# A change to a kernel

A Trainium2 kernel in raw Bass. Each change is traced through the code before it is run; then its result is given, and at the end why.

## The inputs

From the reference program:

~~~python
D_MODEL = 2048
BATCH = 1
SEQ = 256
DEPTH = 1
MEM_LEN = 256
EPS = 1e-6
DN_HEADS = 8
DN_DK = 128
DN_DV = 128
DN_CONV = 4
DN_CHUNK = 64
SWA_HEADS = 8
SWA_KV_HEADS = 2
SWA_DH = 64
WINDOW = 128
SB_HEADS = 4
SB_DH = 128
SB_BLOCK = 128
X_HEADS = 4
X_DH = 128
D_FF = 4096
FFN_CONV = 3
N_BRANCH = 3
DN_QK_WIDTH = DN_HEADS * DN_DK
DN_WIDTH = DN_HEADS * DN_DV
SWA_WIDTH = SWA_HEADS * SWA_DH
SWA_KV_WIDTH = SWA_KV_HEADS * SWA_DH
SB_WIDTH = SB_HEADS * SB_DH
X_WIDTH = X_HEADS * X_DH
IN_SIZES = (2 * DN_QK_WIDTH + DN_WIDTH, DN_WIDTH, DN_HEADS, DN_HEADS, SWA_WIDTH, 2 * SWA_KV_WIDTH, 3 * SB_WIDTH, N_BRANCH * D_MODEL)
IN_COLS = sum(IN_SIZES)
N_MIXERS = 3
N_HEADS = 16
HEAD_DIM = D_MODEL // N_HEADS
D_FF_2 = 4 * D_MODEL
CONV_WIDTH = 31
MOBA_BLOCK = 256
MOBA_TOPK = 3
MOBA_Q_CHUNK = 16
FOX_Q_BLOCK = 128
NORM_EPS = 1e-6
NEG_INF = -1e30
LAYER_MIXERS = tuple(i % N_MIXERS for i in range(DEPTH))
N_CONV = LAYER_MIXERS.count(0)
N_MOBA = LAYER_MIXERS.count(1)
def setup_inputs(seed=0):
    out = dict(first_inputs(seed))
    for name, value in second_inputs(seed + 1).items():
        if name != "x":
            out[name + "_2"] = value
    return out
def setup_inputs(seed=0):
    import zlib
    import numpy as np
    out = dict(_drawn_inputs(seed))
    spreads = {}
    factors = {'norm_mix': 3.388,
     'dn_norm': 8.0,
     'swa_sinks': 29.897,
     'norm_xattn': 8.0,
     'norm_mem': 8.0,
     'norm_ffn': 3.843,
     'norm1_g_2': 4.765,
     'norm2_g_2': 3.184,
     'conv_b_in_2': 4.668,
     'conv_ln_g_2': 4.112,
     'conv_ln_b_2': 4.734,
     'conv_b_out_2': 3.021,
     'conv_dw_b_2': 7.448}
    for name, (base, spread) in spreads.items():
        noise = np.random.default_rng([zlib.crc32(name.encode()), seed]).standard_normal(out[name].shape)
        drawn = base * np.exp(spread * noise) if base else spread * noise
        out[name] = jnp.asarray(drawn.astype(out[name].dtype))
    for name, factor in factors.items():
        out[name] = (out[name] * factor).astype(out[name].dtype)
    return out
~~~

## The kernel

This version passes the check below. Parts that the changes do not touch are left out, as marked.

~~~python
from contextlib import ExitStack, contextmanager
import concourse.bass as bass
from concourse import mybir
ALU = mybir.AluOpType
ACT = mybir.ActivationFunctionType
F32 = mybir.dt.float32
F32R = mybir.dt.float32r
AX_X = mybir.AxisListType.X
P = 128
T = 256
TT = T // P
D = 2048
KT = D // P
CH = 512
# ... lines 15 to 26 left out
MLP = 8192
# ... lines 28 to 36 left out
MOD = 6 * D
MOD_W = 1536
MOD_B = MOD_W // P
MOD_G = MOD // MOD_W
def at(base, *loops):
    for register, step in loops:
# ... lines 43 to 48 left out
    def lay(self, name, sizes, times=1):
# ... lines 50 to 52 left out
    def spot(self, name, c, *loops):
        u, ch, sizes = self.start[name]
        return Spot(u + sum(sizes[:c]), ch + c, sizes[c], loops)
class Spot:
# ... lines 57 to 59 left out
        self.pair = chunk % 2
    def slot(self, k):
        return (self.unit + k) % SLOTS
    def units(self, k):
# ... lines 64 to 71 left out
    def step(self, ins):
        ins.then_inc(self.sem, 1)
        self.n += 1
        return self.n
    def wait(self, n=None):
# ... lines 77 to 86 left out
def build_program(nc, x, mem, w_in, dn_conv, dn_a_log, dn_dt_bias, dn_norm, norm_mix, swa_sinks, w_br_dn, w_br_swa,
# ... lines 88 to 109 left out
    MLP_Q = MLP // D
    MLP_U, MLP_C = 64, 8
    plan.unit += (MLP_Q - 1) * MLP_U
    plan.chunk += (MLP_Q - 1) * MLP_C
    spot = plan.spot
# ... lines 115 to 120 left out
    groups = [
# ... lines 122 to 136 left out
    with ExitStack() as ctx:
        def sb(name, shape, dt=F32, scope=ctx):
            return scope.enter_context(nc.sbuf_tensor(name, shape, dt))
        def sem(name):
            return ctx.enter_context(nc.semaphore(name))
# ... lines 142 to 145 left out
        x_hi = sb("x_hi", [P, KT, T], F32R)
        x_lo = sb("x_lo", [P, KT, T], F32R)
        y_hi = sb("y_hi", [P, KT, T], F32R)
        y_lo = sb("y_lo", [P, KT, T], F32R)
        ident = sb("ident", [P, P])
        ones = sb("ones", [P, P])
# ... lines 152 to 159 left out
        mod = sb("mod", [P, 6 * KT])
# ... lines 161 to 166 left out
        g_sum = sb("g_sum", [2 * DN_H, T])
        beta = sb("beta", [2 * DN_H, T])
        stat = sb("stat", [P, 8, 8])
        eps_col = sb("eps_col", [P, 1])
        with ExitStack() as s:
            rows_in = sb("rows_in", [P, len(groups), P], scope=s)
        with ExitStack() as s:
            norm_x = sb("norm_x", [P, TT, D], scope=s)
            norm_v = sb("norm_v", [P, 2, 2, T], scope=s)
        with ExitStack() as s:
            pad3 = sb("pad3", [P, GROUP, DN_TAPS - 1 + T], scope=s)
            qkv = sb("qkv", [P, 3 * GROUP, T], scope=s)
            z_t = sb("z_t", [P, GROUP, T], scope=s)
            work = sb("work", [P, 4, 1024], scope=s)
# ... lines 181 to 207 left out
        with ExitStack() as s:
            cr_k = sb("cr_k", [P, X_H, T], scope=s)
            cr_v = sb("cr_v", [P, TT, CH], scope=s)
            with ExitStack() as s1:
                norm_x2 = sb("norm_x2", [P, TT, D], scope=s1)
                norm_v2 = sb("norm_v2", [P, 2, 2, T], scope=s1)
                mem_in = sb("mem_in", [P, TT, D], scope=s1)
            with ExitStack() as s1:
                cr_q = sb("cr_q", [P, X_H, T], scope=s1)
                cr_s = sb("cr_s", [P, 8, T], scope=s1)
                cr_pt = sb("cr_pt", [P, 16, P], scope=s1)
                cr_o = sb("cr_o", [P, X_H, T], scope=s1)
            with ExitStack() as s1:
                pad2 = sb("pad2", [P, 4, FF_TAPS - 1 + T], scope=s1)
                ff_g = sb("ff_g", [P, 4, T], scope=s1)
# ... lines 223 to 232 stand in the diff
            with ExitStack() as s1:
                cv_a = sb("cv_a", [P, 4, T], scope=s1)
                cv_g = sb("cv_g", [P, 4, T], scope=s1)
                pad30 = sb("pad30", [P, 4, TAPS - 1 + T], scope=s1)
                cv = sb("cv", [P, KT, T], scope=s1)
                ln_m = sb("ln_m", [P, 2, T], scope=s1)
            with ExitStack() as s1:
                ml_r = sb("ml_r", [P, 4, T], scope=s1)
                ml_t = sb("ml_t", [P, TT, CH], scope=s1)
        sums = ctx.enter_context(nc.psum_tensor("sums", [P, 2, 2, CH], F32))
        small = ctx.enter_context(nc.psum_tensor("small", [P, 4, CH], F32))
        const_made = sem("const_made")
        const_ready = sem("const_ready")
        par_loaded = sem("par_loaded")
        vec_loaded = sem("vec_loaded")
        x_loaded = sem("x_loaded")
# ... lines 249 to 261 left out
        norm_squared = sem("norm_squared")
# ... lines 263 to 265 left out
        norm_turned = sem("norm_turned")
        norm_gained = sem("norm_gained")
        norm_split = sem("norm_split")
# ... lines 269 to 327 left out
        mod_kept = sem("mod_kept")
        final_ready = sem("final_ready")
        diag_made = sem("diag_made")
        diag_summed = sem("diag_summed")
        diag_kept = sem("diag_kept")
# ... lines 333 to 355 left out
        def load_chunk(sp, s, w, row, column, width=CH):
            n = UK * CH // width
            for k in range(s.size):
                src = unit_src(w, row + k * n * P, column, width)
                if s.unit + k >= SLOTS:
                    sp.wait_ge(lo_ready, s.units(k + 1 - SLOTS))
                sp.dma_start(raw[:, s.slot(k), :].rearrange("p (t n) -> p t n", n=width),
                             src).then_inc(raw_loaded[s.slot(k)], 16)
        def round_units(act, s, first, last):
            for k in range(first, last):
                act.wait_ge(raw_loaded[s.slot(k)], s.loads(k))
# ... lines 367 to 384 stand in the diff
                for t in range(n):
                    kt = k * n + t
                    end = kt == s.size * n - 1
                    for b in range(width // P) if turned else range(TT):
                        if turned:
                            o = sums[:, s.pair, b // 2, (b % 2) * T:(b % 2 + 1) * T]
                            wh, wl = hi[:, t, b * P:(b + 1) * P], lo[:, t, b * P:(b + 1) * P]
                            ah, al = a_hi[:, k0 + kt, :], a_lo[:, k0 + kt, :]
                            first = kt == 0 and b % 2 == 0
                            steps = [(wh, ah), (wh, al), (wl, ah)]
                        else:
                            o = sums[:, s.pair, b, 0:width]
                            ah, al = a_hi[:, k0 + kt, b * P:(b + 1) * P], a_lo[:, k0 + kt, b * P:(b + 1) * P]
                            first = kt == 0
                            steps = [(ah, hi[:, t, :]), (ah, lo[:, t, :]), (al, hi[:, t, :])]
                        for i, (l, r) in enumerate(steps):
                            mm = pe.matmul(o, l, r, start=first and i == 0, stop=end and i == 2, skip_group_check=True)
                mm.then_inc(unit_used, 1)
        def chunk_sums(s):
            return sums[:, s.pair, :, :].rearrange("p a n -> p (a n)").rearrange("p (b t) -> p b t", t=T)
        NG = KT // 2
        def rms_act(act, n, src, tmp):
            for t in range(TT):
                act.activation(tmp[:, t, :], src[:, t, :], ACT.Square,
                               accum_out=stat[:, 0, t:t + 1]).then_inc(norm_squared, 1)
            act.wait_ge(norm_mean, n + 1)
            act.activation(stat[:, 2, 0:TT], stat[:, 1, 0:TT], ACT.Sqrt).then_inc(norm_root, 1)
        def rms_dve(dve, own, n):
            dve.wait_ge(norm_squared, TT * (n + 1))
            dve.tensor_scalar(stat[:, 1, 0:TT], stat[:, 0, 0:TT], 1.0 / D, EPS, ALU.mult, ALU.add).then_inc(norm_mean, 1)
# ... lines 415 to 417 left out
        def norm_act(act, n, v, gain, shift=None):
            for g in range(NG):
                act.wait_ge(norm_turned, NG * n + g + 1)
                if g >= 2:
                    act.wait_ge(norm_split, NG * n + g - 1)
                for j in range(2):
                    kt = 2 * g + j
                    ps = small[:, g % 4, j * T:(j + 1) * T]
                    if shift is None:
                        ins = act.activation(v[:, g % 2, j, :], ps, ACT.Copy, scale=gain(kt))
                    else:
# ... lines 429 to 453 stand in the diff
        def soft_dve(dve, own, n, s_t, keys, sink, pt):
            own.step(dve.tensor_reduce(stat[:, 4, :], s_t[:, :, 0:keys], AX_X, ALU.max))
            own.wait()
            if sink is not None:
# ... lines 458 to 460 left out
            dve.tensor_tensor(s_t[:, :, 0:keys], s_t[:, :, 0:keys],
                              stat[:, 4, :].unsqueeze(2).to_broadcast([P, 8, keys]), ALU.subtract).then_inc(soft_max, 1)
# ... lines 463 to 471 left out
            dve.tensor_tensor(s_t[:, :, 0:keys], s_t[:, :, 0:keys],
                              stat[:, 7, :].unsqueeze(2).to_broadcast([P, 8, keys]), ALU.mult).then_inc(soft_prob, 1)
        def soft_act(act, n, s_t, keys, sink, pt, base):
# ... lines 475 to 479 left out
            for i in range(tiles // 4):
                act.wait_ge(soft_turned, base + i + 1)
                act.activation(pt[:, 4 * i:4 * i + 4, :].rearrange("p a b -> p (a b)"), small[:, i, :],
                               ACT.Copy).then_inc(soft_kept, 1)
# ... lines 484 to 497 left out
        def mod_unit(dve, m, kt, *loops):
            dve.wait_ge(mod_loaded[m % 2], at(16 * (m // 2 + 1), *[(r, 8 * n) for r, n in loops]))
            dve.wait_ge(mod_clear, at(m // 16 + 1, *[(r, n // 16) for r, n in loops]))
            if m > 0:
                dve.wait_ge(mod_used, at(m, *loops))
            c = cond[:, kt:kt + 1] if isinstance(kt, int) else cond[:, bass.ds(kt, 1)]
            dve.scalar_tensor_tensor(out=mod_acc[:, :], in0=mod_raw[:, m % 2, :], scalar=c, in1=mod_acc[:, :],
                                     op0=ALU.mult, op1=ALU.add).then_inc(mod_used, 1)
# ... lines 506 to 510 left out
        def mod_keep(dve, q, summed):
            dve.wait_ge(mod_summed, summed)
            dve.tensor_tensor(mod[:, bass.ds(q * MOD_B, MOD_B)], small[:, 3, 0:MOD_B],
                              parm_at("mod_b", q * MOD_B, MOD_B), ALU.add).then_inc(mod_kept, 1)
# ... lines 515 to 517 left out
        def multiply_kv(pe, s):
            pe.wait_ge(bank_read[s.pair], s.reads())
            width = 2 * P
            n = UK * CH // width
            for u in range(s.size):
                pe.wait_ge(lo_ready, s.units(u + 1))
                hi = w_hi[:, s.slot(u), :].rearrange("p (t n) -> p t n", n=width)
                lo = w_lo[:, s.slot(u), :].rearrange("p (t n) -> p t n", n=width)
                for t in range(n):
                    kt = u * n + t
                    end = kt == s.size * n - 1
# ... lines 529 to 533 left out
                    for b in range(TT):
                        c = slice(b * P, (b + 1) * P)
                        for i, (l, r) in enumerate(((x_hi[:, kt, c], wh), (x_hi[:, kt, c], wl), (x_lo[:, kt, c], wh))):
                            mm = pe.matmul(sums[:, s.pair, 1, c], l, r, start=kt == 0 and b == 0 and i == 0,
# ... lines 538 to 558 stand in the diff
        w_rn = work[:, 2:4, :].rearrange("p a n -> p (a n)")
        u0, nw = w_prod[:, 0:HP], w_prod[:, HP:]
# ... lines 561 to 569 left out
        def delta_act(act, own, g):
# ... lines 571 to 588 left out
            with act.Fori(0, LEVELS) as l:
                for c in range(TT):
                    act.wait_ge(sv_prod, l * 2 + (14 * g + c + 1))
                    act.activation(w_prod[:, c * HP:(c + 1) * HP], small[:, c, :], ACT.Copy).then_inc(sv_kept, 1)
            act.wait_ge(dn_step, 4 * g + 1)
            act.activation(u0, small[:, 0, :], ACT.Copy).then_inc(dn_step_kept, 1)
            act.wait_ge(dn_step, 4 * g + 2)
            act.activation(nw, small[:, 1, :], ACT.Copy, scale=-1.0).then_inc(dn_step_kept, 1)
# ... lines 597 to 605 left out
        def delta_dve(dve, own, g):
            dve.wait_ge(dn_rnorm, 2 * g + 1)
            qk = qkv[:, 0:8, :].rearrange("p a t -> p (a t)")
            dve.tensor_tensor(qk, qk, w_rn, ALU.mult).then_inc(dn_unit, 1)
            for x in (w_x, w_xt):
                dve.tensor_copy(x.rearrange("p (a b) -> p a b", b=P),
                                ident[:, :].unsqueeze(1).to_broadcast([P, 8, P])).then_inc(sv_done, 1)
# ... lines 613 to 627 left out
            dve.tensor_tensor(split_chunk(low_t[:, :, :]), split_chunk(low_t[:, :, :]), by_chunk(beta_b[:, :, :]),
                              ALU.mult).then_inc(dn_low, 1)
            dve.wait_ge(dn_qk, g + 1)
            dve.scalar_tensor_tensor(out=qk_t[:, :, :], in0=small[:, 0:2, :], scalar=DK ** -0.5, in1=decay[:, :, :],
                                     op0=ALU.mult, op1=ALU.mult).then_inc(dn_scores, 1)
# ... lines 633 to 757 left out
        def _(sp):
            for j, group in enumerate(groups):
                r = 0
# ... lines 761 to 767 stand in the diff
            sp.dma_start(a_log[0:DN_H, :], dn_a_log.rearrange("a n -> n a")).then_inc(vec_loaded, 16)
            load_chunk(sp, spot("ab", 0), w_in0, 0, C_AB, P)
            for g in range(2):
                for m in range(4):
                    load_chunk(sp, spot("delta", 4 * g + m), w_in0, 0, m * DN_W + g * CH)
# ... lines 773 to 776 left out
            with sp.Fori(0, 4) as i:
                L = (i, *MERGE_L)
# ... lines 779 to 790 left out
            with sp.Fori(0, 2) as f:
                L = (f, FFN_U, FFN_C)
# ... lines 793 to 804 left out
            with sp.Fori(0, MLP_Q) as q:
                L = (q, MLP_U, MLP_C)
# ... lines 807 to 812 left out
            for t in range(TT):
                sp.wait_ge(h_added, ADDED)
                sp.dma_start(out[0].rearrange("(t p) d -> t p d", p=P)[t], h[:, t, :]).then_inc(out_stored, 16)
            sp.wait_ge(out_stored, 16 * TT)
        @block.gpsimd
        def _(pool):
# ... lines 819 to 840 left out
            for l in range(LEVELS):
                half = 1 << l
# ... lines 843 to 853 left out
            def load_mod(q, kt, slot):
                row = kt * P if isinstance(kt, int) else bass.ds(kt * P, P)
                src = mod_w_2[0][row if not isinstance(row, int) else slice(row, row + P), bass.ds(q * MOD_W, MOD_W)]
                pool.dma_start(mod_raw[:, slot, :], src).then_inc(mod_loaded[slot], 16)
# ... lines 858 to 863 left out
            with pool.Fori(1, MOD_G) as q:
                with pool.Fori(0, KT // 2) as v:
                    for j in range(2):
                        pool.wait_ge(mod_used, at(j - 1, (q, KT), (v, 2)))
                        load_mod(q, v * 2 + j, j)
            pool.wait_ge(ff_split, 8)
            pool.wait_ge(mod_kept, MOD_G)
            pool.dma_start(final_b[:, :], norm_final.rearrange("(a n) -> a n", a=1).to_broadcast([P, D])).then_inc(wide_loaded, 16)
            pool.dma_start(bias_b[:, :], conv_b_out_2.to_broadcast([P, D])).then_inc(wide_loaded, 16)
        @block.scalar
        def _(act):
# ... lines 875 to 880 stand in the diff
                act.wait_ge(par_turned, j + 1)
                act.activation(par[:, col[group[0][0]]:col[group[0][0]] + n], small[:, j % 4, 0:n],
                               ACT.Copy).then_inc(par_kept, 1)
            act.wait_ge(par_kept, len(groups))
            act.activation(cond[:, :], parm("c", 0, KT), ACT.Silu).then_inc(cond_made, 1)
# ... lines 886 to 893 stand in the diff
            act.wait_ge(vec_loaded, 48)
            act.activation(a_exp[:, :], a_log[:, :], ACT.Exp)
            finished(s)
            act.activation(beta[:, :], sums[0:2 * DN_H, s.pair, 0, 0:T], ACT.Sigmoid)
            act.activation(work[0:2 * DN_H, 0, 0:T], sums[0:2 * DN_H, s.pair, 0, 0:T], ACT.Identity,
                           bias=dt_b[:, 0:1]).then_inc(bank_read[s.pair], 1)
# ... lines 900 to 902 left out
            act.activation(work[0:2 * DN_H, 1, 0:T], work[0:2 * DN_H, 1, 0:T], ACT.Ln, bias=1.0).then_inc(ab_log, 1)
            for g in range(2):
                for m in range(4):
# ... lines 906 to 908 left out
                    if m < 3:
                        if 3 * g + m:
                            act.wait_ge(tap_done, 4 * DN_TAPS * (3 * g + m))
                        act.activation(pad3[:, :, DN_TAPS - 1:], chunk_sums(s), ACT.Copy).then_inc(bank_read[s.pair], 1)
# ... lines 913 to 921 left out
            act.activation(win_q[:, :, :], chunk_sums(s), ACT.Copy, scale=WIN_DH ** -0.5).then_inc(bank_read[s.pair], 1)
# ... lines 923 to 926 left out
            act.activation(win_v[:, :, :].rearrange("p a b -> p (a b)"), sums[:, s.pair, 1, 0:T],
                           ACT.Copy).then_inc(bank_read[s.pair], 1)
            act.wait_ge(win_twice, 1)
            act.activation(win_k2[:, :, :], small[:, 0:2, 0:T], ACT.Copy).then_inc(win_twice_kept, 1)
            for n, (q, keys) in enumerate(((1, 2 * P), (0, P))):
                soft_act(act, n, soft_s, keys, sinks, soft_pt, 4 * n)
                act.wait_ge(heads_out, n + 1)
                act.activation(heads_o[:, :, q * P:(q + 1) * P], small[:, 0, :].rearrange("p (a b) -> p a b", b=P),
                               ACT.Copy).then_inc(heads_kept, 1)
            for m, (to, scale) in enumerate(((st_q, ST_DH ** -0.5), (st_k, 1.0))):
# ... lines 937 to 939 left out
                act.activation(to[:, :, :], chunk_sums(s), ACT.Copy, scale=scale).then_inc(bank_read[s.pair], 1)
# ... lines 941 to 943 left out
            act.activation(st_v[:, :, :], sums[:, s.pair, :, :], ACT.Copy).then_inc(bank_read[s.pair], 1)
# ... lines 945 to 947 left out
            act.activation(st_e[:, :, :], st_e[:, :, :], ACT.Ln, bias=1.0).then_inc(st_log, 1)
# ... lines 949 to 952 left out
            act.activation(heads_o[:, :, :], small[:, 0:2, :].rearrange("p a n -> p (a n)").rearrange("p (b t) -> p b t", t=T),
                           ACT.Copy).then_inc(heads_kept, 1)
            act.wait_ge(y_split, 4)
            with act.Fori(0, 4) as i:
                L = (i, *MERGE_L)
# ... lines 958 to 969 left out
            act.wait_ge(unit_used, spot("mem_kv", 0).unit)
# ... lines 971 to 977 left out
            act.activation(cr_k[:, :, :], chunk_sums(s), ACT.Copy).then_inc(bank_read[s.pair], 1)
# ... lines 979 to 981 left out
            act.activation(cr_v[:, :, :], sums[:, s.pair, :, :], ACT.Copy).then_inc(bank_read[s.pair], 1)
# ... lines 983 to 988 left out
            act.activation(cr_q[:, :, :], chunk_sums(s), ACT.Copy, scale=X_DH ** -0.5).then_inc(bank_read[s.pair], 1)
            soft_act(act, 2, cr_s, T, None, cr_pt, 6)
            act.wait_ge(heads_out, 4)
            act.activation(cr_o[:, :, :], small[:, 0:2, :].rearrange("p a n -> p (a n)").rearrange("p (b t) -> p b t", t=T),
                           ACT.Copy).then_inc(heads_kept, 1)
# ... lines 994 to 999 left out
            with act.Fori(0, 2) as f:
                L = (f, FFN_U, FFN_C)
                with act.Fori(0, 4) as i:
# ... lines 1003 to 1005 left out
                    act.activation(pad2[:, :, FF_TAPS - 1:], chunk_sums(s), ACT.Copy).then_inc(bank_read[s.pair], 1)
# ... lines 1007 to 1011 left out
                    act.activation(pad2[:, :, FF_TAPS - 1:], chunk_sums(s), ACT.Copy).then_inc(bank_read[s.pair], 1)
                with act.Fori(0, 2) as i:
                    for m in range(2):
                        s = spot("ffn_down", m, L, (i, 16, 2))
                        round_units(act, s, *ahead(s))
            L = (1, FFN_U, FFN_C)
# ... lines 1018 to 1027 stand in the diff
                finished(s)
                for b in range(4):
                    ins = act.activation(cv_a[:, b, :], chunk_sums(s)[:, b, :], ACT.Identity, bias=parm_at("b_in", i * 4 + b))
# ... lines 1031 to 1034 left out
                for b in range(4):
                    ins = act.activation(cv_g[:, b, :], chunk_sums(s)[:, b, :], ACT.Sigmoid,
                                         bias=parm_at("b_in", i * 4 + (KT + b)))
                ins.then_inc(bank_read[s.pair], 1)
            act.wait_ge(ln_sum, 1)
            act.activation(ln_m[:, 0, :], small[:, 0, 0:T], ACT.Copy, scale=1.0 / D).then_inc(ln_mean, 1)
# ... lines 1041 to 1054 left out
            with act.Fori(0, 2) as i:
                for m in range(2):
                    s = spot("conv_out", m, (i, 16, 2))
                    round_units(act, s, *ahead(s))
# ... lines 1059 to 1065 stand in the diff
                        s = spot("mlp_up", m, L, (i, 16, 2))
                        round_units(act, s, *ahead(s))
                        finished(s)
                        act.activation(ml_r[:, :, :], chunk_sums(s), ACT.Relu).then_inc(bank_read[s.pair], 1)
            def down(L, i, last):
                for m in range(2):
                    s = spot("mlp_down", m, L, (i, 16, 2))
                    round_units(act, s, *ahead(s, last and m == 1))
            with act.Fori(0, MLP_Q - 1) as q:
                L = (q, MLP_U, MLP_C)
# ... lines 1076 to 1078 left out
            L = (MLP_Q - 1, MLP_U, MLP_C)
# ... lines 1080 to 1083 left out
        def _(dve):
            own = Own(dve, dve_own)
            def finished(s):
                dve.wait_ge(unit_used, s.units(s.size))
            def add_sums(s, column):
                finished(s)
                c = h[:, :, column:column + CH] if isinstance(column, int) else h[:, :, bass.ds(column, CH)]
# ... lines 1091 to 1102 stand in the diff
            a, e = work[0:2 * DN_H, 0, 0:T], work[0:2 * DN_H, 1, 0:T]
            dve.wait_ge(bank_read[s.pair], s.reads(1))
            dve.scalar_tensor_tensor(out=e, in0=a, scalar=-1.0, in1=a, op0=ALU.mult, op1=ALU.max).then_inc(ab_abs, 1)
# ... lines 1106 to 1110 left out
            for c in range(TT):
                dve.tensor_tensor_scan(g_sum[:, c * P:(c + 1) * P], ones[0:2 * DN_H, :], a[:, c * P:(c + 1) * P], 0.0,
                                       ALU.mult, ALU.add).then_inc(ab_sum, 1)
# ... lines 1114 to 1163 left out
            with own.loop(4, 3) as i:
                L = (i, *MERGE_L)
                clear_mod()
# ... lines 1167 to 1176 stand in the diff
                    gs = spot("merge", m - 3, L)
                    dve.wait_ge(bank_read[gs.pair], gs.reads(1))
                    dve.tensor_tensor(gate[:, m - 3, :, :], chunk_sums(s), gate[:, m - 3, :, :],
                                      ALU.mult).then_inc(bank_read[s.pair], 1)
# ... lines 1181 to 1216 left out
            with own.loop(2, 8) as f:
                L = (f, FFN_U, FFN_C)
                clear_mod()
# ... lines 1220 to 1226 stand in the diff
                            for b in range(4):
                                o, u = to[:, b, :], pad2[:, b, j:j + T]
                                w = parm_at("ffn_conv", at(2 * FF // P * j + FF // P * m + b, (f, KT), (i, 4)))
                                if j == 0:
                                    ins = dve.tensor_scalar(o, u, w, None, ALU.mult)
                                else:
# ... lines 1233 to 1240 stand in the diff
                    own.wait()
                    own.step(dve.tensor_copy(y_hi[:, bass.ds(i * 4, 4), :], ff_v[:, :, :]))
                    own.wait()
                    dve.tensor_tensor(y_lo[:, bass.ds(i * 4, 4), :], ff_v[:, :, :],
                                      y_hi[:, bass.ds(i * 4, 4), :].bitcast(F32), ALU.subtract).then_inc(ff_split, 1)
                mod_keep(dve, at(4, (f, 2)), at(5, (f, 2)))
                clear_mod()
# ... lines 1248 to 1258 stand in the diff
                dve.scalar_tensor_tensor(out=h[:, t, :], in0=h[:, t, :], scalar=stat[:, 3, t:t + 1], in1=final_b[:, :],
                                         op0=ALU.mult, op1=ALU.mult).then_inc(final_ready, 1)
            dve.wait_ge(mod_kept, MOD_G)
            own.step(dve.scalar_tensor_tensor(out=eff[:, :], in0=mod[:, KT:2 * KT], scalar=1.0, in1=parm("n1", 0, KT),
                                              op0=ALU.add, op1=ALU.mult))
# ... lines 1264 to 1270 stand in the diff
                rest_units(dve, s, *ahead(s))
                dve.wait_ge(bank_read[s.pair], s.reads(1))
                s = spot("conv_in", 1, (i, 16, 2))
                rest_units(dve, s, *ahead(s))
                dve.wait_ge(bank_read[s.pair], s.reads(1))
                dve.tensor_tensor(pad30[:, :, TAPS - 1:], cv_a[:, :, :], cv_g[:, :, :], ALU.mult).then_inc(glu_done, 1)
# ... lines 1277 to 1289 left out
            for j in range(4):
                c = cv[:, 4 * j:4 * j + 4, :]
                dve.tensor_tensor(c, c, ln_m[:, 0:1, :].to_broadcast([P, 4, T]), ALU.subtract).then_inc(ln_centred, 1)
            dve.wait_ge(ln_rstd, 1)
            for j in range(4):
                c = cv[:, 4 * j:4 * j + 4, :]
                dve.tensor_tensor(c, c, ln_m[:, 1:2, :].to_broadcast([P, 4, T]), ALU.mult).then_inc(ln_normed, 1)
            for j in range(4):
                c = cv[:, 4 * j:4 * j + 4, :]
                dve.wait_ge(ln_silu, j + 1)
                own.step(dve.tensor_copy(y_hi[:, 4 * j:4 * j + 4, :], c))
                own.wait()
# ... lines 1302 to 1308 stand in the diff
                    rest_units(dve, s, *ahead(s))
                    finished(s)
                    c = bass.ds(at(m * CH, (i, 2 * CH)), CH)
                    wide = (P, TT, CH)
# ... lines 1313 to 1319 stand in the diff
                                              op0=ALU.add, op1=ALU.mult))
# ... lines 1321 to 1328 stand in the diff
                        s = spot("mlp_up", m, L, (i, 16, 2))
                        rest_units(dve, s, *ahead(s))
                        dve.wait_ge(bank_read[s.pair], s.reads(1))
                        own.step(dve.tensor_tensor(ml_r[:, :, :], ml_r[:, :, :], ml_r[:, :, :], ALU.mult))
                        own.wait()
                        y = bass.ds(i * 8 + 4 * m, 4)
                        own.step(dve.tensor_copy(y_hi[:, y, :], ml_r[:, :, :]))
                        own.wait()
                        dve.tensor_tensor(y_lo[:, y, :], ml_r[:, :, :], y_hi[:, y, :].bitcast(F32),
                                          ALU.subtract).then_inc(ml_split, 1)
            def down(L, i, last):
                for m in range(2):
                    s = spot("mlp_down", m, L, (i, 16, 2))
# ... lines 1342 to 1348 stand in the diff
            with own.loop(MLP_Q - 1, 8) as q:
                L = (q, MLP_U, MLP_C)
                up(L)
                with dve.Fori(0, 2) as i:
                    down(L, i, False)
            L = (MLP_Q - 1, MLP_U, MLP_C)
# ... lines 1355 to 1358 left out
        def _(pe):
            pe.wait_ge(const_ready, 1)
            pe.wait_ge(par_loaded, 16 * n_par_loads)
            for j, group in enumerate(groups):
                n = sum(a.shape[0] for _, a in group)
                if j >= 4:
# ... lines 1365 to 1372 stand in the diff
                    ins = pe.transpose(small[:, 0, 32 * a + 16 * c:32 * a + 16 * (c + 1)], rows16[:, c * P:(c + 1) * P],
                                       ident[0:2 * DN_H, 0:2 * DN_H])
# ... lines 1375 to 1434 left out
            with pe.Fori(0, 4) as i:
                L = (i, *MERGE_L)
                for m in range(3):
                    multiply(pe, spot("merge", m, L), x_hi, x_lo, True)
                for m, k0 in ((3, 0), (4, 8), (5, 12)):
                    multiply(pe, spot("merge", m, L), y_hi, y_lo, True, k0=k0)
                mod_sum(pe, at(KT, (i, KT)))
            pe.wait_ge(merged, 4)
            with pe.Fori(0, 2) as i:
# ... lines 1444 to 1454 stand in the diff
                for q in range(TT):
                    ins = pe.matmul(small[:, b, q * T:(q + 1) * T], cr_q[:, b, q * P:(q + 1) * P], cr_k[:, b, :],
# ... lines 1457 to 1465 left out
                                        start=k == 0, stop=k == 1, skip_group_check=True)
            ins.then_inc(heads_out, 1)
# ... lines 1468 to 1477 stand in the diff
                with pe.Fori(0, 2) as i:
                    pe.wait_ge(ff_split, at(4, (f, 4)))
# ... lines 1480 to 1489 stand in the diff
            for kt in range(KT):
                ins = pe.matmul(small[:, 0, 0:T], ones[:, :], cv[:, kt, :], start=kt == 0, stop=kt == KT - 1)
            ins.then_inc(ln_sum, 1)
            for j in range(4):
                pe.wait_ge(ln_square, j + 1)
                for b in range(4):
                    ins = pe.matmul(small[:, 1, 0:T], ones[:, :], (cv_a, cv_g)[j % 2][:, b, :],
                                    start=j == 0 and b == 0, stop=j == 3 and b == 3)
                ins.then_inc(ln_var, 1)
            pe.wait_ge(cv_split, 4)
# ... lines 1500 to 1516 stand in the diff
        'mlp_w2_2', 'conv_w_in_2', 'conv_b_in_2', 'conv_dw_w_2', 'conv_dw_b_2', 'conv_ln_g_2', 'conv_ln_b_2',
# ... lines 1518 to 1532 left out
~~~

## The check

Each version is built for the chip and then run in the instruction-level simulator with its race detector on. The run must end, and the outputs must be finite and agree with the reference within bounds. A version can fail by a data race, a semaphore race, a deadlock, NaN or inf, wrong values, a read of memory that it has not written, or a refusal by the build. The simulator fills memory that was never written with NaN and refuses most reads of bytes that still belong to an earlier tile.

## Change 1, to the kernel above

~~~diff
--- before.py
+++ after.py
@@ -223,10 +223,10 @@
                 ff_v = sb("ff_v", [P, 4, T], scope=s1)
         mods.close()
         with ExitStack() as s:
-            gate_b = sb("gate_b", [P, D], scope=s)
+            gate_b = sb("gate_b", [P, 2, D], scope=s)
             bias_b = sb("bias_b", [P, D], scope=s)
-            diag = sb("diag", [P, 4, P], scope=s)
             with ExitStack() as s1:
+                diag = sb("diag", [P, KT, P], scope=s1)
                 norm_x3 = sb("norm_x3", [P, TT, D], scope=s1)
                 norm_v3 = sb("norm_v3", [P, 2, 2, T], scope=s1)
                 final_b = sb("final_b", [P, D], scope=s1)
@@ -367,18 +367,23 @@
                 if s.unit + k >= SLOTS:
                     act.wait_ge(unit_used, s.units(k + 1 - SLOTS))
                 act.activation(w_hi[:, s.slot(k), :], raw[:, s.slot(k), :], ACT.Copy).then_inc(hi_ready, 1)
-        def rest_units(dve, s, first, last):
+        def rest_units(dve, s, first, last, between=None, times=0):
             for k in range(first, last):
                 dve.wait_ge(hi_ready, s.units(k + 1))
                 dve.tensor_tensor(w_lo[:, s.slot(k), :], raw[:, s.slot(k), :], w_hi[:, s.slot(k), :].bitcast(F32),
                                   ALU.subtract).then_inc(lo_ready, 1)
+                n, of = k - first, last - first
+                for j in range(n * times // of, (n + 1) * times // of):
+                    between(j)
         def ahead(s, last=False):
             return SLOTS, s.size + (0 if last else SLOTS)
-        def multiply(pe, s, a_hi, a_lo, turned, width=CH, k0=0):
+        def multiply(pe, s, a_hi, a_lo, turned, width=CH, k0=0, before=None):
             if s.chunk >= 2:
                 pe.wait_ge(bank_read[s.pair], s.reads())
             n = UK * CH // width
             for k in range(s.size):
+                if before is not None:
+                    before(k * n, (k + 1) * n)
                 pe.wait_ge(lo_ready, s.units(k + 1))
                 hi = w_hi[:, s.slot(k), :].rearrange("p (t n) -> p t n", n=width)
                 lo = w_lo[:, s.slot(k), :].rearrange("p (t n) -> p t n", n=width)
@@ -429,25 +434,34 @@
                         ins = act.activation(v[:, g % 2, j, :], ps, ACT.Identity, scale=gain(kt), bias=shift(kt))
                 ins.then_inc(norm_gained, 1)
         def norm_dve(dve, own, n, src, tmp, v, a_hi, a_lo):
+            scale_rows(dve, src, tmp)
+            split_channels(dve, own, n, v, a_hi, a_lo)
+        def scale_rows(dve, src, tmp):
             for t in range(TT):
                 dve.tensor_scalar(tmp[:, t, :], src[:, t, :], stat[:, 3, t:t + 1], None, ALU.mult).then_inc(norm_scaled, 1)
+        def split_channels(dve, own, n, v, a_hi, a_lo):
             for g in range(NG):
                 dve.wait_ge(norm_gained, NG * n + g + 1)
                 own.step(dve.tensor_copy(a_hi[:, 2 * g:2 * g + 2, :], v[:, g % 2, :, :]))
                 own.wait()
                 dve.tensor_tensor(a_lo[:, 2 * g:2 * g + 2, :], v[:, g % 2, :, :],
                                   a_hi[:, 2 * g:2 * g + 2, :].bitcast(F32), ALU.subtract).then_inc(norm_split, 1)
-        def norm_pe(pe, n, tmp):
+        def norm_pe(pe, n, tmp, s, a_hi, a_lo, turned, width=CH):
+            def turn(first, last):
+                for g in range(first, last):
+                    if g >= 4:
+                        pe.wait_ge(norm_gained, NG * n + g - 3)
+                    for j in range(2):
+                        for t in range(TT):
+                            ins = pe.transpose(small[:, g % 4, j * T + t * P:j * T + (t + 1) * P],
+                                               tmp[:, t, (2 * g + j) * P:(2 * g + j + 1) * P], ident[:, :])
+                    ins.then_inc(norm_turned, 1)
+            def before(tile, end):
+                turn(min(tile // 2 + 4, NG), min(end // 2 + 4, NG))
+                pe.wait_ge(norm_split, NG * n + end // 2)
             pe.wait_ge(norm_scaled, TT * (n + 1))
-            for g in range(NG):
-                if g >= 4:
-                    pe.wait_ge(norm_gained, NG * n + g - 3)
-                for j in range(2):
-                    for t in range(TT):
-                        ins = pe.transpose(small[:, g % 4, j * T + t * P:j * T + (t + 1) * P],
-                                           tmp[:, t, (2 * g + j) * P:(2 * g + j + 1) * P], ident[:, :])
-                ins.then_inc(norm_turned, 1)
-            pe.wait_ge(norm_split, NG * (n + 1))
+            turn(0, 4)
+            multiply(pe, s, a_hi, a_lo, turned, width, before=before)
         def win_scores(b, keys):
             at_ = (4 * (b % 2) + b // 2) * keys
             return small[:, at_ // CH, at_ % CH:at_ % CH + keys]
@@ -538,21 +552,22 @@
                                            stop=end and i == 2, skip_group_check=True)
                 mm.then_inc(unit_used, 1)
         def wide_dve(dve, n, blk):
+            if n:
+                dve.wait_ge(diag_summed, 4 * n)
+            m = mod[:, blk * KT:(blk + 1) * KT].unsqueeze(2).to_broadcast([P, KT, P])
+            dve.tensor_tensor(diag[:, :, :], ident[:, :].unsqueeze(1).to_broadcast([P, KT, P]), m,
+                              ALU.mult).then_inc(diag_made, 1)
+        def wide_pe(pe, n):
+            pe.wait_ge(diag_made, n + 1)
             for j in range(4):
-                if n or j:
-                    dve.wait_ge(diag_summed, 4 * n + j)
-                m = mod[:, blk * KT + 4 * j:blk * KT + 4 * j + 4].unsqueeze(2).to_broadcast([P, 4, P])
-                dve.tensor_tensor(diag[:, :, :], ident[:, :].unsqueeze(1).to_broadcast([P, 4, P]), m,
-                                  ALU.mult).then_inc(diag_made, 1)
-        def wide_pe(pe, n):
-            for j in range(4):
-                pe.wait_ge(diag_made, 4 * n + j + 1)
-                pe.matmul(small[:, j, :], ones[:, :], diag[:, :, :].rearrange("p a b -> p (a b)"), start=True,
-                          stop=True).then_inc(diag_summed, 1)
+                if n:
+                    pe.wait_ge(diag_kept, j + 1)
+                pe.matmul(small[:, j, :], ones[:, :], diag[:, 4 * j:4 * j + 4, :].rearrange("p a b -> p (a b)"),
+                          start=True, stop=True).then_inc(diag_summed, 1)
         def wide_act(act, n):
             for j in range(4):
                 act.wait_ge(diag_summed, 4 * n + j + 1)
-                act.activation(gate_b[:, j * CH:(j + 1) * CH], small[:, j, :], ACT.Copy, bias=1.0).then_inc(diag_kept, 1)
+                act.activation(gate_b[:, n, j * CH:(j + 1) * CH], small[:, j, :], ACT.Copy, bias=1.0).then_inc(diag_kept, 1)
         HP = GROUP * P
         w_x, w_xt, w_off, w_prod = (work[:, i, :] for i in range(4))
         w_sq = work[:, 0:2, :].rearrange("p a n -> p (a n)")
@@ -761,7 +776,6 @@
                 for _, a in group:
                     sp.dma_start(rows_in[r:r + a.shape[0], j, :], a).then_inc(par_loaded, 16)
                     r += a.shape[0]
-            sp.dma_start(h[:, :, :], x[0].rearrange("(t p) d -> p t d", p=P)).then_inc(x_loaded, 16)
             sp.dma_start(sinks[:, :], swa_sinks.to_broadcast([P, WIN_H])).then_inc(vec_loaded, 16)
             sp.wait_ge(const_made, 1)
             sp.dma_start(dt_b[0:DN_H, :], dn_dt_bias.rearrange("a n -> n a")).then_inc(vec_loaded, 16)
@@ -875,6 +889,9 @@
             own = Own(act, act_own)
             def finished(s, more=0):
                 act.wait_ge(unit_used, s.units(s.size))
+            act.dma_start(h[:, :, :], x[0].rearrange("(t p) d -> p t d", p=P)).then_inc(x_loaded, 16)
+            act.wait_ge(x_loaded, 16)
+            rms_act(act, 0, h, norm_x)
             act.wait_ge(const_ready, 1)
             for j, group in enumerate(groups):
                 n = sum(a.shape[0] for _, a in group)
@@ -886,8 +903,6 @@
             round_units(act, spot("ab", 0), 0, 2)
             round_units(act, spot("delta", 0), 0, 2)
             act.wait_ge(eps_made, 1)
-            act.wait_ge(x_loaded, 16)
-            rms_act(act, 0, h, norm_x)
             norm_act(act, 0, norm_v, lambda kt: parm("mix", kt))
             s = spot("ab", 0)
             round_units(act, s, *ahead(s))
@@ -1018,10 +1033,11 @@
             added(act, spot("ffn_down", 0, L, (1, 16, 2)), spot("ffn_down", 1, L, (1, 16, 2)))
             act.wait_ge(mod_kept, MOD_G)
             rms_act(act, 4, h, norm_x3)
+            for n in range(2):
+                wide_act(act, n)
             act.wait_ge(final_ready, TT)
             rms_act(act, 5, h, norm_x3)
             norm_act(act, 4, norm_v3, lambda kt: eff[:, kt:kt + 1], lambda kt: mod[:, kt:kt + 1])
-            wide_act(act, 0)
             with act.Fori(0, 4) as i:
                 s = spot("conv_in", 0, (i, 16, 2))
                 round_units(act, s, *ahead(s))
@@ -1059,7 +1075,6 @@
             act.wait_ge(h_added, 4)
             rms_act(act, 6, h, norm_x3)
             norm_act(act, 5, norm_v3, lambda kt: eff[:, kt:kt + 1], lambda kt: mod[:, 3 * KT + kt:3 * KT + kt + 1])
-            wide_act(act, 1)
             def up(L):
                 with act.Fori(0, 2) as i:
                     for m in range(2):
@@ -1091,12 +1106,13 @@
                 dve.tensor_tensor(c, sums[:, s.pair, :, :], c, ALU.add).then_inc(bank_read[s.pair], 1)
             def clear_mod():
                 dve.memset(mod_acc[:, :], 0.0).then_inc(mod_clear, 1)
-            rest_units(dve, spot("ab", 0), 0, 2)
-            rest_units(dve, spot("delta", 0), 0, 2)
             dve.memset(eps_col[:, :], EPS).then_inc(eps_made, 1)
             dve.wait_ge(x_loaded, 16)
             rms_dve(dve, own, 0)
-            norm_dve(dve, own, 0, h, norm_x, norm_v, x_hi, x_lo)
+            scale_rows(dve, h, norm_x)
+            rest_units(dve, spot("ab", 0), 0, 2)
+            rest_units(dve, spot("delta", 0), 0, 2)
+            split_channels(dve, own, 0, norm_v, x_hi, x_lo)
             own.step(dve.memset(pad3[:, :, 0:DN_TAPS - 1], 0.0))
             s = spot("ab", 0)
             rest_units(dve, s, *ahead(s))
@@ -1167,10 +1183,8 @@
                 kt = 0
                 for m, units in enumerate((5, 5, 4, 2, 0, 0)):
                     s = spot("merge", m, L)
-                    rest_units(dve, s, *ahead(s))
-                    for _ in range(units):
-                        mod_unit(dve, kt, kt, (i, KT))
-                        kt += 1
+                    rest_units(dve, s, *ahead(s), lambda j: mod_unit(dve, kt + j, kt + j, (i, KT)), units)
+                    kt += units
                     if m < 3:
                         continue
                     finished(s)
@@ -1220,7 +1234,8 @@
                 with own.loop(4, 2) as i:
                     for m, to in enumerate((ff_g, ff_v)):
                         s = spot("ffn_up", m, L, (i, 16, 2))
-                        rest_units(dve, s, *ahead(s))
+                        rest_units(dve, s, *ahead(s), lambda j: mod_unit(dve, 4 * KT + 2 * m + j, i * 4 + (2 * m + j),
+                                                                         (f, 2 * KT), (i, 4)), 2)
                         dve.wait_ge(bank_read[s.pair], s.reads(1))
                         base = TAPS_DN + 4 * FF_TAPS * m
                         for j in range(FF_TAPS):
@@ -1233,8 +1248,6 @@
                                     dve.wait_ge(tap_done, at(base + 4 * (j - 1) + b + 1, (f, 32 * FF_TAPS), (i, 8 * FF_TAPS)))
                                     ins = dve.scalar_tensor_tensor(out=o, in0=u, scalar=w, in1=o, op0=ALU.mult, op1=ALU.add)
                                 ins.then_inc(tap_done, 1)
-                        for k in range((0, 3)[m], (3, 4)[m]):
-                            mod_unit(dve, 4 * KT + k, i * 4 + k, (f, 2 * KT), (i, 4))
                     dve.wait_ge(tap_done, at(TAPS_DN + 8 * FF_TAPS, (f, 32 * FF_TAPS), (i, 8 * FF_TAPS)))
                     dve.wait_ge(silu_done, at(1, (f, 4), (i, 1)))
                     own.step(dve.tensor_tensor(ff_v[:, :, :], ff_v[:, :, :], ff_g[:, :, :], ALU.mult))
@@ -1248,11 +1261,13 @@
                 with dve.Fori(0, 2) as i:
                     for m in range(2):
                         s = spot("ffn_down", m, L, (i, 16, 2))
-                        rest_units(dve, s, *ahead(s))
-                        for k in range(4 * m, 4 * m + 4):
-                            mod_unit(dve, 5 * KT + k, i * 8 + k, (f, 2 * KT), (i, 8))
+                        rest_units(dve, s, *ahead(s), lambda j: mod_unit(dve, 5 * KT + 4 * m + j, i * 8 + (4 * m + j),
+                                                                         (f, 2 * KT), (i, 8)), 4)
                         add_sums(s, at(m * CH, (i, 2 * CH)))
                 mod_keep(dve, at(5, (f, 2)), at(6, (f, 2)))
+            dve.wait_ge(mod_kept, MOD_G)
+            wide_dve(dve, 0, 2)
+            wide_dve(dve, 1, 5)
             rms_dve(dve, own, 4)
             dve.wait_ge(wide_loaded, 32)
             for t in range(TT):
@@ -1264,7 +1279,6 @@
             dve.wait_ge(final_ready, TT)
             rms_dve(dve, own, 5)
             norm_dve(dve, own, 4, h, norm_x3, norm_v3, x_hi, x_lo)
-            wide_dve(dve, 0, 2)
             own.step(dve.memset(pad30[:, :, 0:TAPS - 1], 0.0))
             with dve.Fori(0, 4) as i:
                 s = spot("conv_in", 0, (i, 16, 2))
@@ -1302,7 +1316,7 @@
                 dve.tensor_tensor(y_lo[:, 4 * j:4 * j + 4, :], c, y_hi[:, 4 * j:4 * j + 4, :].bitcast(F32),
                                   ALU.subtract).then_inc(cv_split, 1)
             tmp = cv_a[:, :, :].rearrange("p a b -> p (a b)").rearrange("p (t n) -> p t n", n=CH)
-            dve.wait_ge(diag_kept, 4)
+            dve.wait_ge(diag_kept, 8)
             with own.loop(2, 2) as i:
                 for m in range(2):
                     s = spot("conv_out", m, (i, 16, 2))
@@ -1313,7 +1327,7 @@
                     dve.tensor_tensor(tmp, sums[:, s.pair, :, :], bias_b[:, c].unsqueeze(1).to_broadcast(wide),
                                       ALU.add).then_inc(bank_read[s.pair], 1)
                     dve.wait_ge(bank_read[s.pair], s.reads(1))
-                    own.step(dve.tensor_tensor(tmp, tmp, gate_b[:, c].unsqueeze(1).to_broadcast(wide), ALU.mult))
+                    own.step(dve.tensor_tensor(tmp, tmp, gate_b[:, 0, c].unsqueeze(1).to_broadcast(wide), ALU.mult))
                     own.wait()
                     dve.tensor_tensor(h[:, :, c], h[:, :, c], tmp, ALU.add).then_inc(h_added, 1)
             own.step(dve.scalar_tensor_tensor(out=eff[:, :], in0=mod[:, 4 * KT:5 * KT], scalar=1.0, in1=parm("n2", 0, KT),
@@ -1321,8 +1335,6 @@
             dve.wait_ge(h_added, 4)
             rms_dve(dve, own, 6)
             norm_dve(dve, own, 5, h, norm_x3, norm_v3, x_hi, x_lo)
-            wide_dve(dve, 1, 5)
-            dve.wait_ge(diag_kept, 8)
             def up(L):
                 with own.loop(2, 4) as i:
                     for m in range(2):
@@ -1342,7 +1354,7 @@
                     rest_units(dve, s, *ahead(s, last and m == 1))
                     finished(s)
                     c = bass.ds(at(m * CH, (i, 2 * CH)), CH)
-                    dve.tensor_tensor(ml_t[:, :, :], sums[:, s.pair, :, :], gate_b[:, c].unsqueeze(1).to_broadcast((P, TT, CH)),
+                    dve.tensor_tensor(ml_t[:, :, :], sums[:, s.pair, :, :], gate_b[:, 1, c].unsqueeze(1).to_broadcast((P, TT, CH)),
                                       ALU.mult).then_inc(bank_read[s.pair], 1)
                     dve.wait_ge(bank_read[s.pair], s.reads(1))
                     dve.tensor_tensor(h[:, :, c], h[:, :, c], ml_t[:, :, :], ALU.add).then_inc(h_added, 1)
@@ -1365,8 +1377,7 @@
                     pe.wait_ge(par_kept, j - 3)
                 pe.transpose(small[:, j % 4, 0:n], rows_in[0:n, j, :], ident[0:n, 0:n]).then_inc(par_turned, 1)
             pe.wait_ge(par_kept, len(groups))
-            norm_pe(pe, 0, norm_x)
-            multiply(pe, spot("ab", 0), x_hi, x_lo, True, P)
+            norm_pe(pe, 0, norm_x, spot("ab", 0), x_hi, x_lo, True, P)
             pe.wait_ge(ab_sum, TT)
             for a, rows16 in enumerate((g_sum, beta)):
                 for c in range(TT):
@@ -1444,11 +1455,9 @@
                 for m in range(2):
                     multiply(pe, spot("mix_out", m, (i, 16, 2)), m_hi, m_lo, False)
             pe.wait_ge(mod_kept, 4)
-            norm_pe(pe, 1, norm_x2)
-            multiply(pe, spot("mem_kv", 0), y_hi, y_lo, True)
+            norm_pe(pe, 1, norm_x2, spot("mem_kv", 0), y_hi, y_lo, True)
             multiply(pe, spot("mem_kv", 1), y_hi, y_lo, False)
-            norm_pe(pe, 2, norm_x2)
-            multiply(pe, spot("cross_q", 0), x_hi, x_lo, True)
+            norm_pe(pe, 2, norm_x2, spot("cross_q", 0), x_hi, x_lo, True)
             for s in (spot("mem_kv", 0), spot("mem_kv", 1), spot("cross_q", 0)):
                 pe.wait_ge(bank_read[s.pair], s.reads(1))
             for b in range(X_H):
@@ -1468,10 +1477,9 @@
             pe.wait_ge(y_split, 5)
             for m in range(4):
                 multiply(pe, spot("cross_out", m), y_hi, y_lo, False)
-            norm_pe(pe, 3, norm_x2)
-            with pe.Fori(0, 2) as f:
+            def half(f, first):
                 L = (f, FFN_U, FFN_C)
-                with pe.Fori(0, 4) as i:
+                with pe.Fori(first, 4) as i:
                     for m in range(2):
                         multiply(pe, spot("ffn_up", m, L, (i, 16, 2)), x_hi, x_lo, True)
                 mod_sum(pe, at(5 * KT, (f, 2 * KT)))
@@ -1480,10 +1488,17 @@
                     for m in range(2):
                         multiply(pe, spot("ffn_down", m, L, (i, 16, 2)), y_hi, y_lo, False)
                 mod_sum(pe, at(6 * KT, (f, 2 * KT)))
+            norm_pe(pe, 3, norm_x2, spot("ffn_up", 0), x_hi, x_lo, True)
+            multiply(pe, spot("ffn_up", 1), x_hi, x_lo, True)
+            half(0, 1)
+            half(1, 0)
             pe.wait_ge(mod_kept, MOD_G)
-            norm_pe(pe, 4, norm_x3)
-            wide_pe(pe, 0)
-            with pe.Fori(0, 4) as i:
+            for n in range(2):
+                wide_pe(pe, n)
+            pe.wait_ge(diag_kept, 8)
+            norm_pe(pe, 4, norm_x3, spot("conv_in", 0), x_hi, x_lo, True)
+            multiply(pe, spot("conv_in", 1), x_hi, x_lo, True)
+            with pe.Fori(1, 4) as i:
                 for m in range(2):
                     multiply(pe, spot("conv_in", m, (i, 16, 2)), x_hi, x_lo, True)
             pe.wait_ge(cv_tap, 4 * 4 * TAPS)
@@ -1500,17 +1515,24 @@
             with pe.Fori(0, 2) as i:
                 for m in range(2):
                     multiply(pe, spot("conv_out", m, (i, 16, 2)), y_hi, y_lo, False)
-            norm_pe(pe, 5, norm_x3)
-            wide_pe(pe, 1)
-            with pe.Fori(0, MLP_Q) as q:
-                L = (q, MLP_U, MLP_C)
-                with pe.Fori(0, 2) as i:
-                    for m in range(2):
-                        multiply(pe, spot("mlp_up", m, L, (i, 16, 2)), x_hi, x_lo, True)
+            def up(L, i):
+                for m in range(2):
+                    multiply(pe, spot("mlp_up", m, L, (i, 16, 2)), x_hi, x_lo, True)
+            def down(L, q):
                 with pe.Fori(0, 2) as i:
                     pe.wait_ge(ml_split, at(4, (q, 4)))
                     for m in range(2):
                         multiply(pe, spot("mlp_down", m, L, (i, 16, 2)), y_hi, y_lo, False)
+            norm_pe(pe, 5, norm_x3, spot("mlp_up", 0), x_hi, x_lo, True)
+            multiply(pe, spot("mlp_up", 1), x_hi, x_lo, True)
+            L = (0, MLP_U, MLP_C)
+            up(L, 1)
+            down(L, 0)
+            with pe.Fori(1, MLP_Q) as q:
+                L = (q, MLP_U, MLP_C)
+                with pe.Fori(0, 2) as i:
+                    up(L, i)
+                down(L, q)
 _INS = ['x', 'mem', 'w_in', 'dn_conv', 'dn_a_log', 'dn_dt_bias', 'dn_norm', 'norm_mix', 'swa_sinks', 'w_br_dn',
         'w_br_swa', 'w_br_sb', 'w_o', 'norm_xattn', 'norm_mem', 'w_xq', 'w_xkv', 'w_xo', 'norm_ffn', 'w_up',
         'ffn_conv', 'w_down', 'norm_final', 'c_2', 'norm1_g_2', 'norm2_g_2', 'mod_w_2', 'mod_b_2', 'mlp_w1_2',
~~~

### Trace

Step 1. The hunks, in order.
- `gate_b` becomes `[P, 2, D]` (8 to 16 KiB per partition). `diag` becomes `[P, KT, P]` (2 to 8 KiB) and moves to the front of the `norm_x3` scope.
- `rest_units` gains a callback; `multiply` gains `before`.
- `norm_dve` is cut into `scale_rows` and `split_channels`; `norm_pe` interleaves transposes with the first multiply (`small`, `norm_turned`, `norm_gained`, `norm_split`).
- `wide_dve`, `wide_pe` and `wide_act` make one diagonal per gate (`diag_made`, `diag_summed`, `diag_kept`, four `small` banks).
- The load of `h` moves from the sync queue to the scalar queue, and `rms_act(act, 0, h, norm_x)` moves ahead of the `par` loop.
- On the Scalar engine, both `wide_act` calls come after `rms_act` 4.
- On the Vector engine, `rms_dve` 0 and `scale_rows` go ahead of the first `rest_units`; `mod_unit` calls become callbacks; both `wide_dve` calls follow the last `mod_keep`; `diag_kept` is awaited at 8; the `gate_b` readers gain an index.
- On the Tensor engine, the first trips of several loops are peeled.

Step 2. Buffers. The second `s1` scope starts with `cv_a` and `cv_g` (4 KiB each), so `diag` at 0 to 8 KiB shares their bytes if scopes reuse space. Is `diag` still read when `cv_a` is written? `cv_a` is written after `finished(s)` on `conv_in`, whose matmuls follow `wide_pe` on the in-order Tensor queue and `pe.wait_ge(diag_kept, 8)`. That closes it. `norm_x3` moves to 8 to 24 KiB, over `pad30` and most of `cv`; `pad30` is cleared after `split_channels` has waited for all of `norm_gained`, hence after every transpose. The second use follows `h_added` 4. The whole SBUF total cannot be formed from the printed lines.

Step 3. `rest_units` callbacks. For merge, `n * times // of` ends at `times` on the last unit, so 5, 5, 4 and 2 calls give kt 0 to 15. The lambda reads `kt`, but it is called inside `rest_units` before `kt += units`. For `ffn_up`, two calls per m give k = 0, 1 and 2, 3; before it was 3 and 1, the same order. For `ffn_down`, four per m as before. Counts on `mod_used` stay in sequence.

Step 4. `norm_pe` interleaving. `UK` is left out; `MLP_U, MLP_C = 64, 8` gives 8 units per chunk, so two channel tiles per unit. After `turn(0, 4)`, unit k = 0 does `turn(4, 5)` and awaits `norm_split` 8n + 1; k = 3 does `turn(7, 8)`; k = 4 turns nothing; k = 7 awaits 8n + 8. Could this deadlock? All eight groups are turned once units 0 to 2 have been multiplied, and those need `lo_ready` for three units prepared in advance. `ahead` prepares `SLOTS` units of the next chunk; the opening code prepares two of `ab` and two of `delta`, which suggests four. For `ab`, n is 8: `turn(4, 8)`, then `norm_split` 4, then 8. Bank g % 4 is rewritten only after `norm_gained` 8n + g - 3. No cycle appears.

Step 5. The wide path. n = 0: the Vector engine makes `diag_made` 1; the Tensor engine writes `small` banks 0 to 3, `diag_summed` 1 to 4. n = 1: `dve.wait_ge(diag_summed, 4)` guards the rewrite of `diag`, and `pe.wait_ge(diag_kept, j + 1)` guards bank j. The Scalar engine awaits 4n + j + 1 and ends at `diag_kept` 8. `mod` is read after `dve.wait_ge(mod_kept, MOD_G)`. The Tensor engine's `mod_kept` wait also covers the last `mod_keep` read of bank 3. Closed.

Step 6. The moved `rms_act` 0. It now runs after only `act.wait_ge(x_loaded, 16)`, and writes `tmp[:, t, :]`, that is all of `norm_x`, 16 KiB per partition. Which bytes are these? The allocation reads `with ExitStack() as s: rows_in = sb("rows_in", [P, len(groups), P], scope=s)`, and directly after it a new `with ExitStack() as s: norm_x = sb("norm_x", [P, TT, D], scope=s)`. The line numbers are contiguous, so nothing is allocated between them. `rows_in` is freed when its scope ends, so `norm_x` starts where `rows_in` did.

Who uses `rows_in` at that time? The sync queue loads it: `sp.dma_start(rows_in[r:r + a.shape[0], j, :], a).then_inc(par_loaded, 16)`. The Tensor engine reads it after `pe.wait_ge(par_loaded, 16 * n_par_loads)` with `pe.transpose(small[:, j % 4, 0:n], rows_in[0:n, j, :], ...)`.

Before the change, `rms_act` 0 stood behind `act.wait_ge(par_kept, len(groups))`, which followed every transpose. Now the `par` loop comes after it. Is another order left? The Scalar engine's earlier waits are `x_loaded` alone, and `h` is now loaded from the scalar queue, independent of the sync queue. The Trainium skill's DMA page says nothing orders DMAs across the 16 engines and that the completion semaphore is the ordering an author has. `par_loaded` is not awaited by the Scalar engine before the Square.

So the Square writes of `norm_x` are unordered against the DMA writes of `rows_in`, and against the transposes that read it.

Step 7. The same place on the Vector engine. `scale_rows(dve, h, norm_x)` follows `rms_dve` 0, whose printed wait is `norm_squared`; lines 415 to 417 are left out, and would need to await the root. The Scalar side reaches its root without waiting on `par_kept`, so that chain gives no order with `rows_in` either. These writes also race with the transposes. If the squares land after the loads, parameters such as `mix` and `n1` come out as squared activations; if before, the loads overwrite `norm_x`.

Step 8. `eps_made` is no longer awaited before `rms_act` 0. The printed lines of `rms_act` read `stat`, not `eps_col`, so nothing is lost. `h` lies outside the reused scopes as far as printed; its allocation is left out.

Step 9. Weighing. The peeled loops, the gate diagonals and the callbacks close. The unclosed fault is step 6: with `rows_in` and `norm_x` sharing bytes and no semaphore path between them, the race exists on every schedule, and it is met at the very start of the kernel. Wrong parameters would be a later consequence. The expectation is that the race detector reports `norm_x` against `rows_in`.

Verdict before the run: it fails with a data race (chance of passing: 4 in 100).

### Result

The version failed with a data race.

~~~text
RaceCondition: Single-core race (core 0)
WRITE(norm_x) without proper synchronization with prior op WRITE(rows_in) that updates par_loaded to 16, but this WRITE only waited on par_loaded >= 0. The prior op is SDMA packets on HWDGE queue of SP (qSPDynamicHW) engines 0,1,2,3,4,5,6,7,8,9,10,11,12,13,14,15 (#0 on engine 0).
Prior Instruction I-52 :  SP DMACopy out=[dt.float32@rows_in_set:[[1280, 16], [1, 128]]] in=[dt.float32@in_norm_mix_dram_set:[[128, 16], [1, 128]]] queue=qSPDynamicHW mode=Copy oob_is_err=True cce_op=AluOpType.bypass single_packet=False ant_dge_precooked=True  update:S[par_loaded]+=16
Current Instruction I-1987 : ACT Activation wait:S[x_loaded]>=16 out=[dt.float32@norm_x_set:[[4096, 128], [1, 2048]], dt.float32@stat_set:[[64, 128], [1, 1]]] in=[dt.float32@h_set:[[4096, 128], [1, 2048]], 0, 1, 0] func=ActivationFunctionType.Square  update:S[norm_squared]++1
~~~

## Trying a fix

Step 6 found it: I-1987, the Square waiting only on `x_loaded`, writes `norm_x` over `rows_in`, which I-52 loads under `par_loaded`. A repair must give both disjoint bytes in one scope; waiting on `par_kept` first would undo the early norm. This also covers step 7's `scale_rows`.

~~~diff
--- before.py
+++ after.py
@@ -170,8 +170,7 @@
         eps_col = sb("eps_col", [P, 1])
         with ExitStack() as s:
-            rows_in = sb("rows_in", [P, len(groups), P], scope=s)
-        with ExitStack() as s:
             norm_x = sb("norm_x", [P, TT, D], scope=s)
             norm_v = sb("norm_v", [P, 2, 2, T], scope=s)
+            rows_in = sb("rows_in", [P, len(groups), P], scope=s)
         with ExitStack() as s:
             pad3 = sb("pad3", [P, GROUP, DN_TAPS - 1 + T], scope=s)
~~~

`norm_x` and `norm_v` keep their places. `rows_in`, 5 KiB by its stride of 1280, follows at 20 KiB, so the scope ends near 25 KiB, below the 36 of the next scope's printed buffers. Its new bytes are reused by `z_t` and `work`, whose printed writes follow `par_kept` through the norm and the matmuls. The risk is left-out code, or a second fault in the new layouts, loops or waits that the first one hid. Chance of passing: 85 in 100.

The patched version passed the check.

The run confirms that separate bytes for `rows_in` and `norm_x` clear the conflict, in a version that was not run on a chip. The patch cures the fault and gives up only shared space. The "must" in the text before the patch is too strong: moving the Square behind the `par` loop, where `act.wait_ge(par_kept, len(groups))` stands, would also order it, though less early. No `z_t` write is printed, so the forecast's order for `z_t` is a guess.

## Why change 1 failed

The rule comes from the code and the message: reused bytes need a semaphore path from their old users on other engines or queues to the new write. In the kernel before the change, `act.wait_ge(par_kept, len(groups))` stood ahead of the Square, behind every load and transpose. The patch needs no such path between `rows_in` and `norm_x`, since they no longer share bytes; the later buffers that reuse the new bytes of `rows_in` still need one.

A chip would likely be harmed too (not run): loads and Squares reach the same SBUF bytes on separate queues, so parameters can be overwritten before the transposes read them (the squares themselves are scratch that nothing reads).

The trace in hindsight. The trace reached the real cause, and step 6 decided it.

Step 4 rested partly on a guess, four slots, since the value of `SLOTS` is left out; its printed trips recount correctly, including groups 4 to 7 for `ab`. Step 7 rested on left-out lines of `rms_dve`. Step 2 could form no full space total.

The patched version keeps the interleaving, the `diag` layout and the callbacks, so in the simulator those doubts are settled, as is the missing `eps_made` wait of step 8. The race of step 7 is the same overlap and goes with it.

To carry over. When a block is moved ahead of a wait, check whether its output shares bytes with a buffer of an earlier closed scope, and whether the removed wait was what ordered that buffer's loads and reads before the new write.
